# A change to a kernel

A Trainium2 kernel in raw Bass. Each change is traced through the code before it is run; then its result is given, and at the end why.

## The inputs

From the reference program:

~~~python
D_MODEL = 1024
BATCH = 1
SEQ = 256
DEPTH = 1
POOL_WINDOWS = (2, 4, 8, 16)
N_POOL_GROUPS = len(POOL_WINDOWS)
POOL_WIDTH = D_MODEL // 2
POOL_GROUP = POOL_WIDTH // N_POOL_GROUPS
N_HEADS = 4
HEAD_DIM = D_MODEL // 16
V_HEAD_DIM = 2 * HEAD_DIM
QK_WIDTH = N_HEADS * 2 * HEAD_DIM
ATTN_WIDTH = N_HEADS * V_HEAD_DIM
Q_BLOCK = 128
OFF_POOL = 0
OFF_Q = OFF_POOL + POOL_WIDTH
OFF_K = OFF_Q + QK_WIDTH
OFF_V = OFF_K + QK_WIDTH
OFF_GP = OFF_V + ATTN_WIDTH
OFF_GA = OFF_GP + D_MODEL
IN_WIDTH = OFF_GA + D_MODEL
N_GROUPS = 4
EXPERTS_PER_GROUP = 8
N_EXPERTS = N_GROUPS * EXPERTS_PER_GROUP
TOP_K = 2
D_EXPERT = D_MODEL // 2
ROW_BLOCK = 512
EPS = 1e-6
DEPTH_2 = 2
NUM_MIXERS = 4
RMS_EPS = 1e-6
ROPE_THETA = 500000.0
ATTN_BLOCK = 128
SSM_D_INNER = 2 * D_MODEL
SSM_HEAD_DIM = 64
SSM_N_HEADS = SSM_D_INNER // SSM_HEAD_DIM
SSM_D_STATE = 128
SSM_N_GROUPS = 8
SSM_CONV = 4
SSM_CHUNK = 128
SSM_BC_DIM = SSM_N_GROUPS * SSM_D_STATE
SSM_DT_MIN = 0.001
SSM_DT_MAX = 0.1
def setup_inputs(seed=0):
    out = dict(first_inputs(seed))
    for name, value in second_inputs(seed + 1).items():
        if name != "x":
            out[name + "_2"] = value
    return out
def setup_inputs(seed=0):
    import zlib
    import numpy as np
    out = dict(_drawn_inputs(seed))
    spreads = {}
    factors = {'q_norm_g': 3.627,
     'k_norm_g': 5.664,
     'lambda_k1': 8.0,
     'lambda_q2': 8.0,
     'subln_g': 6.114,
     'b_router_group': 5.578,
     'b_router_expert': 3.218,
     'norm_w_2': 2.897,
     'final_norm_w_2': 2.869,
     'ssm_conv_b_2': 3.236,
     'ssm_D_2': 7.093,
     'ssm_norm_w_2': 4.241,
     'mla_q_norm_w_2': 8.0,
     'mla_kv_norm_w_2': 8.0}
    for name, (base, spread) in spreads.items():
        noise = np.random.default_rng([zlib.crc32(name.encode()), seed]).standard_normal(out[name].shape)
        drawn = base * np.exp(spread * noise) if base else spread * noise
        out[name] = __import__('jax').numpy.asarray(drawn.astype(out[name].dtype))
    for name, factor in factors.items():
        out[name] = (out[name] * factor).astype(out[name].dtype)
    return out
~~~

## The kernel

This version passes the check below. Parts that the changes do not touch are left out, as marked.

~~~python
import math
from contextlib import ExitStack
import numpy as np
import concourse.bass as bass
from concourse import mybir
F32 = mybir.dt.float32
F32R = mybir.dt.float32r
BF16 = mybir.dt.bfloat16
I32 = mybir.dt.int32
ALU = mybir.AluOpType
ACT = mybir.ActivationFunctionType
AX_X = mybir.AxisListType.X
P = 128
T = 256
NB = T // P
D = 1024
KT = D // P
# ... lines 18 to 29 left out
SG, SR, SP_, SN = 8, 4, 64, 128
SH = SG * SR
CONV = 4
# ... lines 33 to 40 left out
PIECES_A = 48
# ... lines 42 to 46 left out
def constants():
# ... lines 48 to 58 left out
    put("ident", np.eye(P))
    put("eps", np.full((P, 1), EPS))
    put("upto", i[:, None] <= i[None, :])
    put("before", i[:, None] < i[None, :])
    put("ones", np.ones((P, P)))
# ... lines 64 to 79 left out
PARAM_WIDTHS = dict(
    g1=KT, g2=KT, gs=KT, gm=KT, pool_scale=4, qg=1, kg=1, subln=1, lam=4 * HD1, router_b=NG + NE,
    conv_w=32 * CONV, conv_b=32, dt_b=SH, a_log=SH, d_skip=SH, ssm_g=16, cq_g=3, ckv_g=2,
    router_w=KT * (NG + NE), pool_w=4 * P)
# ... lines 84 to 88 left out
def program(nc, weights, params, consts, x, final_g, out, cmap, stages="1ESM"):
    NCONST = sum(w for _, w in cmap.values())
    ctx = ExitStack()
    with ctx:
        def sbuf(name, shape, dt=F32):
            return ctx.enter_context(nc.sbuf_tensor(name, shape, dt))
        ring = sbuf("ring", [P, RING, UNIT])
# ... lines 96 to 102 stand in the diff
        work = sbuf("work", [P, 18496])
        small = sbuf("small", [P, 96])
        more32 = sbuf("more32", [1, 1], I32)
        bank = [ctx.enter_context(nc.psum_tensor(f"bank{b}", [P, 512], F32)) for b in range(8)]
        def C(name):
            o, w = cmap[name]
            return con[:, o:o + w]
        def C16(name):
            return C(name).bitcast(BF16)
# ... lines 112 to 122 left out
        def buf(at, *shape):
            return view(work, at, *shape)
        def three(ap, b):
            return ap.rearrange("p (a b) -> p a b", b=b)
# ... lines 127 to 129 left out
        def S(name):
            if name not in sems:
                sems[name] = ctx.enter_context(nc.semaphore(name))
            return sems[name]
        ident = C("ident")
        eps = C("eps")
# ... lines 136 to 138 left out
        def new_tile(pe, name):
            b = turn[0] % 8
            turn[0] += 1
            used[b] += 1
            where[name] = (b, used[b])
            if used[b] > 1:
                pe.wait_ge(drained[b], used[b] - 1)
            return bank[b]
        def is_filled(ins, name):
            ins.then_inc(filled[where[name][0]], 1)
            piece_at[name] = len(last_use)
        def wait_filled(e, name):
            e.wait_ge(filled[where[name][0]], where[name][1])
        def is_drained(ins, name):
            ins.then_inc(drained[where[name][0]], 1)
        def wait_drained(e, name):
            e.wait_ge(drained[where[name][0]], where[name][1])
        def tile(name):
            return bank[where[name][0]]
# ... lines 158 to 168 left out
        piece_at, hi_at = {}, {}
        units_used = S("units_used")
        def slot_of(n):
            return (n // 2 if n < first_b else (n - first_b) // 2) % RING
        def raw_wait(e, n):
            u = n // 2 if n < first_b else (n - first_b) // 2
            e.wait_ge((raw_a if n < first_b else raw_b)[u % RING], 16 * (u // RING + 1))
        first_b = PIECES_A if "1" in stages else 0
        first_m = first_b + (PIECES_S if "S" in stages else 0)
# ... lines 178 to 184 left out
        A_v, A_sig = buf(5184, NB, 512), buf(6208, KT, 2, T)
# ... lines 186 to 190 left out
        E_xn, E_hnT, E_xe = buf(0, NB, D), buf(2048, KT, T), buf(4096, KT, P)
# ... lines 192 to 194 left out
        XW = PASSES * NE + 2
        E_rank, E_w = buf(8448, NB, XW), buf(8448 + 2 * XW, NB, XW)
        E_t = 9000
        S_xn = buf(4096, NB, D)
        S_BT, S_CT = buf(0, SG, T), buf(2048, SG, T)
        S_junk = buf(0, 16, T)
# ... lines 201 to 207 stand in the diff
        M_kr, M_rt = buf(18240, T), buf(3584, 2, 512)
        M_z, M_kn, M_v = buf(4608, MH, T), buf(8704, MH, T), buf(12800, NB, 2048)
        M_junk = buf(8704, 4, 512)
        M_qn, M_qr = buf(0, 4, T), buf(1024, 2, T)
        M_p, M_pT = buf(1536, 3, 384), buf(2688, 2, 384)
        F_out, F_g = buf(4608, NB, D), buf(17000, D)
        ckv0, cq0 = 8, 13
        def splitter(e, limit, split):
            done = [0]
            def until(n):
                while done[0] <= min(n, limit[0] - 1):
                    split(done[0])
                    done[0] += 1
            return until
# ... lines 222 to 232 left out
        def xs_out(j, await_tile):
            n = f"xsT{j}"
            await_tile(n)
            is_drained(nc.vector.tensor_copy(S_xs[:, :, j * P:j * P + P], three(tile(n)[:, 0:T], P)), n)
        block = ctx.enter_context(nc.Block())
        @block.tensor
        def _(pe):
            def next_piece():
                n = len(last_use)
                pe.wait_ge(split_lo, n + 1)
                return n
            def piece_used(name=None, sem=None, count=0):
                if name is not None:
                    sem, count = filled[where[name][0]], where[name][1]
                last_use.append((sem, count))
            def products(out, a, b, first, last):
                for i, (p, q) in enumerate(((0, 0), (0, 1), (1, 0))):
                    m = pe.matmul(out, a[p], b[q], start=first and i == 0, stop=last and i == 2)
                return m
            def wpart(n, at, width):
                return [w[:, n % WBUFS, at:at + width] for w in (w_hi, w_lo)]
            def xpart(k, lo=0, hi=T):
                return [x_[:, k, lo:hi] for x_ in (x_hi, x_lo)]
            part_count = [0]
            def token_piece(names, n, kts, k0, kall, width, x0):
                if k0 == 0:
                    ts = [new_tile(pe, nm) for nm in names]
                    token_piece.ts = ts
                ts = token_piece.ts
                for b in range(NB):
                    for k in range(kts):
                        m = products(ts[b][:, 0:width], xpart(x0 + k0 + k, b * P, b * P + P),
                                     wpart(n, k * width, width), k0 + k == 0, k0 + k == kall - 1)
                    if k0 + kts == kall:
                        is_filled(m, names[b])
# ... lines 268 to 273 left out
            def token_tiles(names, kall, kts, width, x0):
                for k0 in range(0, kall, kts):
                    token_piece(names, next_piece(), kts, k0, kall, width, x0)
            def channels(t, c0, n, at, step, kts, x0):
                for k in range(kts):
                    m = products(t[:, c0:c0 + T], wpart(n, at + k * step, P), xpart(x0 + k), k == 0, k == kts - 1)
                return m
            def channel_tile(name, kts=KT, x0=0):
                n = next_piece()
                t = new_tile(pe, name)
                is_filled(channels(t, 0, n, 0, P, kts, x0), name)
                piece_used(name)
            def channel_pair(name, kts=KT, x0=0):
                t = new_tile(pe, name)
                n = next_piece()
# ... lines 289 to 291 left out
                n = next_piece()
                is_filled(channels(t, T, n, 0, P, kts, x0), name)
# ... lines 294 to 310 left out
            if "1" in stages:
# ... lines 312 to 323 left out
                def scores(h):
                    for m_ in range(2):
# ... lines 326 to 328 left out
                        pe.matmul(t[:, 0:384], C16("ident16"), C16("alibi")[:, h * 384:(h + 1) * 384], start=True, stop=False,
                                  skip_group_check=True)
# ... lines 331 to 385 left out
                for j in range(KT):
                    nm = f"up{j}"
# ... lines 388 to 390 left out
                    is_filled(channels(t, T, n, 4 * P, P, 4, 12), nm)
                    piece_used(nm)
                pe.wait_ge(S("mix_ready"), KT)
                for c in range(2):
                    token_tiles([f"wo{c}_{b}" for b in range(NB)], KT, 2, 512, 0)
            if "E" in stages:
# ... lines 397 to 399 left out
                t = new_tile(pe, n)
                NL = NG + NE
                for b in range(NB):
                    for k in range(KT):
                        m = pe.matmul(t[:, b * NL:(b + 1) * NL], E_hnT[:, k, b * P:b * P + P],
                                      PR("router_w")[:, k * NL:(k + 1) * NL], start=(k == 0), stop=(k == KT - 1))
                is_filled(m, n)
                n = "rank"
                t = new_tile(pe, n)
                pe.wait_ge(S("member_ready"), 1)
                mem = buf(E_t + 600, NB, NE)
                pe.matmul(t[:, 0:NE], C("before"), mem[:, 0, :], start=True, stop=True)
                pe.matmul(t[:, NE:2 * NE], C("ones"), mem[:, 0, :], start=True, stop=False)
                pe.matmul(t[:, NE:2 * NE], C("before"), mem[:, 1, :], start=False, stop=True)
                pe.matmul(t[:, 2 * NE:3 * NE], C("ones"), mem[:, 0, :], start=True, stop=False)
                is_filled(pe.matmul(t[:, 2 * NE:3 * NE], C("ones"), mem[:, 1, :], start=False, stop=True), n)
# ... lines 416 to 418 left out
                for b in range(NB):
                    for j in range(2):
                        m = pe.matmul(bank[2 * b + j][:, :], ident, res[:, b, j * 512:(j + 1) * 512],
                                      start=True, stop=False, skip_group_check=True)
# ... lines 423 to 437 left out
                with pe.Fori(0, rounds) as it:
                    for two in range(2):
# ... lines 440 to 442 left out
                        for b in range(NB):
                            m = pe.transpose(A[:, b * P:b * P + P], E_SW[:, b, :], ident)
# ... lines 445 to 461 left out
                        for k in range(4):
                            m = pe.transpose(Dk[:, k * P:k * P + P], E_hd[:, k * P:k * P + P], ident)
# ... lines 464 to 470 left out
                        for q, sem in enumerate((S("y0_out"), S("y1_out"))):
                            pe.wait_ge(sem, i + 1)
                            for b in range(NB):
                                m = pe.matmul(bank[2 * b + q][:, :], E_SWT[:, b * P:b * P + P], E_y[:, q, :],
                                              start=False, stop=False, skip_group_check=True)
                        m.then_inc(S("scattered"), 1)
                pe.wait_ge(S("moe_taken"), 4)
# ... lines 478 to 489 stand in the diff
                    n = f"xsT{j}"
                    t = new_tile(pe, n)
                    pe.wait_ge(S("conv_out"), 16 + j + 1)
                    for b in range(NB):
                        m = pe.transpose(t[:, b * P:b * P + P], S_xsT[:, j % 3, b * P:b * P + P], ident)
# ... lines 495 to 500 stand in the diff
                    token_tiles([f"z{c}_{b}" for b in range(NB)], KT, 2, 512, 0)
                    if c == 0:
                        turn_xs(14)
# ... lines 504 to 510 stand in the diff
                for i in range(2):
                    n = f"Bt{i}"
                    t = new_tile(pe, n)
                    for k in range(4):
                        m = pe.transpose(t[:, k * P:k * P + P], S_BT[:, 4 * i + k, 0:P], ident)
                    is_filled(m, n)
                for i in range(2):
                    wait_drained(pe, f"Bt{i}")
                for j in range(16):
                    wait_drained(pe, f"xsT{j}")
                def decays(i):
                    g, c = divmod(i, 2)
                    n = f"seg{i}"
# ... lines 524 to 534 stand in the diff
                    is_filled(pe.matmul(t[:, 0:P], S_BT[:, g, c * P:c * P + P], S_CT[:, g, c * P:c * P + P],
                                        start=True, stop=True), n)
                def mixes(i):
                    g, c = divmod(i, 2)
                    n = f"yd{i}"
                    t = new_tile(pe, n)
                    wait_drained(pe, f"cb{i}")
                    pe.wait_ge(S("xdt_ready"), i + 1)
                    for r in range(SR):
                        m = pe.matmul(t[:, r * SP_:(r + 1) * SP_], S_M[:, i % 2, r * P:r * P + P],
                                      S_xdt[:, i % 2, r * SP_:(r + 1) * SP_], start=True, stop=True)
                    if c == 0:
                        is_filled(m, n)
                        n = f"st{g}"
                        t = new_tile(pe, n)
# ... lines 550 to 554 left out
                    is_filled(m, n)
                for i in range(2 * SG + 1):
                    if i < 2 * SG:
# ... lines 558 to 561 left out
                for i in range(8):
                    n = f"yT{i}"
                    t = new_tile(pe, n)
                    for k in range(2):
                        for b in range(NB):
                            m = pe.transpose(t[:, k * T + b * P:k * T + b * P + P],
                                             S_xs[:, b, (2 * i + k) * P:(2 * i + k + 1) * P], ident)
                    is_filled(m, n)
# ... lines 570 to 572 left out
            if "M" in stages:
                norm_T("n4", M_xn)
                norm_T_wait("n4")
                token_tiles(["cq0", "cq1"], KT, 2, MQL, 0)
                token_tiles(["ckv0", "ckv1"], KT, 4, MKVL, 0)
# ... lines 578 to 582 left out
                t = new_tile(pe, n)
                for k in range(2):
                    for b in range(NB):
                        m = pe.transpose(t[:, k * T + b * P:k * T + b * P + P], M_ckv[:, b, k * P:k * P + P], ident)
                is_filled(m, n)
                for i, ks in enumerate(((0, 1), (2,))):
                    n = f"cqT{i}"
                    t = new_tile(pe, n)
                    for j, k in enumerate(ks):
                        for b in range(NB):
                            m = pe.transpose(t[:, j * T + b * P:j * T + b * P + P], M_cq[:, b, k * P:k * P + P], ident)
                    is_filled(m, n)
                wait_drained(pe, "ckvT0")
                for i in range(MH // 4):
                    n = next_piece()
                    for q in range(2):
                        nm = f"kn{2 * i + q}"
                        t = new_tile(pe, nm)
                        channels(t, 0, n, 4 * q * P, P, 2, ckv0)
                        is_filled(channels(t, T, n, (4 * q + 2) * P, P, 2, ckv0), nm)
                    piece_used(nm)
# ... lines 604 to 607 left out
                def queries(nm):
                    n = next_piece()
                    t = new_tile(pe, nm)
                    channels(t, 0, n, 0, P, 3, cq0)
                    is_filled(channels(t, T, n, 3 * P, P, 3, cq0), nm)
                    piece_used(nm)
                def m_scores(h):
# ... lines 615 to 619 left out
                    t = new_tile(pe, n)
# ... lines 621 to 624 left out
                    pe.matmul(t[:, 0:P], qr[:, 0:P], M_kr[lo:lo + 64, 0:P], start=False, stop=False,
                              skip_group_check=True)
                    is_filled(pe.matmul(t[:, P:384], qr[:, P:T], M_kr[lo:lo + 64, :], start=False, stop=True,
                                        skip_group_check=True), n)
# ... lines 629 to 635 left out
                def m_values(h):
# ... lines 637 to 640 left out
                    pe.matmul(t[:, 0:T], M_v[:, 0, h * P:h * P + P], pT[:, 0:T], start=True, stop=False,
                              skip_group_check=True)
                    is_filled(pe.matmul(t[:, P:T], M_v[:, 1, h * P:h * P + P], pT[:, T:384], start=False, stop=True,
                                        skip_group_check=True), n)
# ... lines 645 to 664 left out
        def _(act):
# ... lines 666 to 674 left out
            until = splitter(act, limit, split_high)
            def await_tile(name):
                until(piece_at[name] + 2)
                wait_filled(act, name)
            x_count = [0]
            def high(dst, src, **kw):
                nc.scalar.activation(dst, src, ACT.Copy, **kw).then_inc(S("x_high"), 1)
                x_count[0] += 1
                return x_count[0]
            def high_tiles(tag, gain, tiles, n_per, k0):
                for i in range(tiles):
                    n = f"{tag}{i}"
                    await_tile(n)
# ... lines 688 to 696 left out
            def take(name, dst, src, func=ACT.Copy, **kw):
                await_tile(name)
                is_drained(nc.scalar.activation(dst, src, func, **kw), name)
# ... lines 700 to 702 left out
            if "1" in stages:
                norm_stats("n1", A_xn)
                act.wait_ge(S("lam_dot"), 1)
                nc.scalar.activation(lamv[:, 2:4], lamv[:, 0:2], ACT.Exp).then_inc(S("lam_exp"), 1)
                until(1)
                high_tiles("n1_T", PR("g1"), 4, 2, 0)
                for i in range(4):
                    until(2 * i + 3)
# ... lines 711 to 719 left out
                for i in range(4):
                    n = f"sq{i}"
                    await_tile(n)
                    is_drained(nc.scalar.activation(A_sq[:, 2 * i:2 * i + 2, :], three(tile(n)[:, :], T), ACT.Sqrt,
                                                    bias=eps, scale=1.0 / HD1), n)
                def exps(h):
                    for m_ in range(2):
                        n = f"s{h}_{m_}"
                        await_tile(n)
# ... lines 729 to 732 left out
                        nc.scalar.activation(A_p[:, 2 * (h % 2) + m_, 0:P], tile(n)[:, 0:P], ACT.Exp,
                                             bias=mx[:, q:q + 1], accum_out=sm[:, q:q + 1])
                        is_drained(nc.scalar.activation(A_p[:, 2 * (h % 2) + m_, P:384], tile(n)[:, P:384], ACT.Exp,
                                                        bias=mx[:, q + 1:q + 2], accum_out=sm[:, q + 1:q + 2]), n)
# ... lines 737 to 740 left out
                for g in range(4):
                    n = f"pw{g}"
                    await_tile(n)
                    hi_at[n] = high(x_hi[:, 8 + g, :], tile(n)[:, 0:T], scale=PR("pool_scale")[:, g:g + 1])
# ... lines 745 to 750 left out
                nc.scalar.activation(rt[:, 0:8], ss[:, 0:8], ACT.Sqrt, bias=eps, scale=1.0 / P)\
                    .then_inc(S("o_rt"), 1)
                for i in range(2):
                    n = f"oT{i}"
                    await_tile(n)
                    hi_at[n] = high(x_hi[:, 12 + 2 * i:14 + 2 * i, :], three(tile(n)[:, :], T), scale=sg08)
                for j in range(KT):
                    until(piece_at[f"up{j}"] + 2)
                    act.wait_ge(S("mix_sum"), j + 1)
                    hi_at["mix", j] = high(x_hi[:, j, :], A_m32[:, j % 4, :])
                until(PIECES_A)
            if "E" in stages:
# ... lines 763 to 769 left out
                nc.scalar.activation(gap, gap, ACT.Exp).then_inc(S("route_exp"), 1)
# ... lines 771 to 773 left out
                with act.Fori(0, rounds) as it:
                    for two in range(2):
# ... lines 776 to 779 left out
                        nc.scalar.activation(E_hdT, three(Dk[:, :], P), ACT.Copy).then_inc(S("hdt_out"), 1)
                        act.wait_ge(units_used, i * PAIR_UNITS + 12)
                        nc.scalar.activation(E_y[:, 1, :], Cb[:, :], ACT.Copy).then_inc(S("y1_out"), 1)
                act.wait_ge(S("scattered"), rounds * 2)
                for b in range(NB):
                    nc.scalar.activation(res[:, b, 0:512], bank[2 * b][:, :], ACT.Copy).then_inc(S("moe_taken"), 1)
            if "S" in stages:
                if "E" in stages:
                    act.wait_ge(S("moe_taken"), 4)
                limit[0] = first_b + PIECES_S
                norm_stats("n3", S_xn)
                V = lambda k: S_dt[:, k, :]
                until(first_b + 1)
                high_tiles("n3_T", PR("gs"), 4, 2, 0)
                until(first_b + 2)
                act.wait_ge(S("dt_abs"), 1)
                link(nc.scalar.activation(V(3), V(2), ACT.Exp, scale=-1.0))
                link(nc.scalar.activation(V(11)[:, 0:SH], PR("a_log"), ACT.Exp))
                nc.scalar.activation(V(4), V(3), ACT.Ln, bias=1.0).then_inc(S("dt_ln"), 1)
                act.wait_ge(S("pad_zero"), 1)
                for j in range(32):
                    n = f"xbc{j}"
                    src = tile(n)[:, 0:T]
                    await_tile(n)
# ... lines 804 to 806 left out
                    nc.scalar.activation(S_raw[:, j % 3, 3:3 + T], src, ACT.Copy)
                    is_drained(nc.scalar.activation(S_cv[:, j % 3, :], src, ACT.Identity,
                                                    scale=PR("conv_w")[:, ch * CONV + 3:ch * CONV + 4],
                                                    bias=PR("conv_b")[:, ch:ch + 1]), n)
                    if j >= 1:
                        conv_silu(j - 1, act)
                conv_silu(31, act)
                for c in range(4):
                    for b in range(NB):
# ... lines 816 to 821 stand in the diff
                    g, c = divmod(i, 2)
                    n = f"seg{i}"
# ... lines 824 to 834 stand in the diff
                for i in range(2 * SG):
                    wait_drained(act, f"yd{i}")
                for i in range(2 * SG):
                    g, c = divmod(i, 2)
                    m = nc.scalar.activation(S_junk[:, i, :], S_xs[:, c, g * 256:(g + 1) * 256], ACT.Square,
                                             accum_out=ss[:, c * SG + g:c * SG + g + 1])
                link(m)
                nc.scalar.activation(rt[:, :], ss[:, :], ACT.Sqrt, bias=eps, scale=1.0 / 256).then_inc(S("y_rt"), 1)
                high_tiles("yT", PR("ssm_g"), 8, 2, 0)
                until(first_b + PIECES_S)
# ... lines 845 to 847 left out
            if "M" in stages:
                limit[0] = first_m + PIECES_M
                norm_stats("n4", M_xn)
                until(first_m + 1)
                high_tiles("n4_T", PR("gm"), 4, 2, 0)
                for b in range(NB):
                    n = f"cq{b}"
                    await_tile(n)
                    nc.scalar.activation(M_cq[:, b, :], tile(n)[:, 0:MQL], ACT.Copy)
                    is_drained(nc.scalar.activation(M_junk[:, b, 0:MQL], tile(n)[:, 0:MQL], ACT.Square,
                                                    accum_out=ss[:, b:b + 1]), n)
                for b in range(NB):
                    n = f"ckv{b}"
                    await_tile(n)
                    nc.scalar.activation(M_ckv[:, b, :], tile(n)[:, 0:MKVL], ACT.Copy)
                    is_drained(nc.scalar.activation(M_junk[:, 2 + b, 0:MKVL], tile(n)[:, 0:MKVL], ACT.Square,
# ... lines 864 to 866 left out
                nc.scalar.activation(rt[:, 0:2], ss[:, 0:2], ACT.Sqrt, bias=eps, scale=1.0 / MQL)
                nc.scalar.activation(rt[:, 2:4], ss[:, 2:4], ACT.Sqrt, bias=eps, scale=1.0 / MKVL)\
                    .then_inc(S("lat_rt"), 1)
                for i in range(MH // 2):
                    take(f"mz{i}", M_z[:, 2 * i:2 * i + 2, :], three(tile(f"mz{i}")[:, :], T), ACT.Silu)
                high_tiles("ckvT", PR("ckv_g"), 1, 2, ckv0)
                high_tiles("cqT", PR("cq_g"), 2, 2, cq0)
                for i in range(MH // 2):
                    take(f"kn{i}", M_kn[:, 2 * i:2 * i + 2, :], three(tile(f"kn{i}")[:, :], T))
                def q_copy(i):
                    take(f"qn{i}", M_qn[:, 2 * (i % 2):2 * (i % 2) + 2, :], three(tile(f"qn{i}")[:, :], T))
                def o_high(h):
                    until(piece_at[f"mo{h}"] + 2)
                    wait_drained(act, f"mo{h}")
                    hi_at["g", h] = high(x_hi[:, h, :], M_z[:, h, :])
                q_copy(0)
                for h in range(MH):
                    n = f"ms{h}"
                    await_tile(n)
# ... lines 886 to 889 left out
                    nc.scalar.activation(M_p[:, h % 3, 0:P], tile(n)[:, 0:P], ACT.Exp, scale=MSCALE,
                                         bias=mx[:, q:q + 1], accum_out=sm[:, q:q + 1])
                    is_drained(nc.scalar.activation(M_p[:, h % 3, P:384], tile(n)[:, P:384], ACT.Exp, scale=MSCALE,
                                                    bias=mx[:, q + 1:q + 2], accum_out=sm[:, q + 1:q + 2]), n)
# ... lines 894 to 901 left out
                until(first_m + PIECES_M)
# ... lines 903 to 913 left out
        def _(dve):
# ... lines 915 to 922 left out
            until = splitter(dve, limit, split_low)
            def await_tile(name):
                until(piece_at[name] + 2)
                wait_filled(dve, name)
# ... lines 927 to 930 left out
            def low_tiles(tag, gain, tiles, n_per, k0):
                for i in range(tiles):
                    n = f"{tag}{i}"
                    await_tile(n)
# ... lines 935 to 940 left out
                    is_drained(m, n)
# ... lines 942 to 947 left out
            def norm_out(tag, dst, gain):
                for i in range(KT // 2):
                    n = f"{tag}_T{i}"
                    wait_filled(dve, n)
                    is_drained(v.tensor_tensor(dst[:, 2 * i:2 * i + 2, :], three(tile(n)[:, :], T),
                                               PR(gain)[:, 2 * i:2 * i + 2].unsqueeze(2).to_broadcast([P, 2, T]),
                                               ALU.mult), n)
            def residual(tag):
                for c in range(2):
                    for b in range(NB):
                        n = f"{tag}{c}_{b}"
                        await_tile(n)
                        dst = res[:, b, c * 512:(c + 1) * 512]
                        is_drained(v.tensor_tensor(dst, tile(n)[:, :], dst, ALU.add), n)
# ... lines 962 to 967 left out
            if "1" in stages:
# ... lines 969 to 983 left out
                for j in range(8):
                    n = f"qk{j}"
                    await_tile(n)
                    is_drained(v.tensor_copy(A_qk[:, j, :], tile(n)[:, 0:T]), n)
# ... lines 988 to 1005 left out
                def maxima(h):
                    for m_ in range(2):
                        n = f"s{h}_{m_}"
                        await_tile(n)
# ... lines 1010 to 1029 left out
                def probs_out(h):
                    n = f"at{h}"
                    await_tile(n)
                    if h >= 2:
                        wait_filled(dve, f"o{h - 2}")
                    is_drained(v.tensor_copy(A_aT[:, h % 2, :], tile(n)[:, 0:384]), n)
                def o_out(h):
                    n = f"o{h}"
                    await_tile(n)
                    is_drained(v.tensor_copy(A_o[:, :, h * P:h * P + P], three(tile(n)[:, 0:T], P)), n)
# ... lines 1040 to 1047 left out
                for g in range(4):
                    n = f"pw{g}"
                    await_tile(n)
                    is_drained(low(n, x_lo[:, 8 + g, :], tile(n)[:, 0:T], PR("pool_scale")[:, g:g + 1],
# ... lines 1052 to 1058 left out
                for i in range(2):
                    n = f"oT{i}"
                    await_tile(n)
                    sl = slice(12 + 2 * i, 14 + 2 * i)
                    is_drained(low(n, x_lo[:, sl, :], three(tile(n)[:, :], T), sg08, x_hi[:, sl, :], hi_at[n]), n)
# ... lines 1064 to 1067 left out
                for j in range(KT):
                    n = f"up{j}"
                    await_tile(n)
                    if j >= 2:
                        dve.wait_ge(S("mix_sum"), j - 1)
                    is_drained(v.tensor_tensor(three(A_gt[:, j % 2, :], T), three(tile(n)[:, :], T), A_sig[:, j, :, :],
# ... lines 1074 to 1078 left out
            if "E" in stages:
# ... lines 1080 to 1092 left out
                is_drained(v.tensor_tensor(lg, three(tile(n)[:, 0:NB * NL], NL),
# ... lines 1094 to 1106 left out
                link(v.tensor_tensor(le.rearrange("p b (g e) -> p b g e", e=EPG),
                                     lg[:, :, NG:NL].rearrange("p b (g e) -> p b g e", e=EPG),
                                     g1h.unsqueeze(3).to_broadcast([P, NB, NG, EPG]), ALU.add))
# ... lines 1110 to 1122 left out
                v.tensor_tensor(e1, e1, c3.to_broadcast([P, NB, NE]), ALU.mult)
                link(v.tensor_tensor(e2, e2, c2.to_broadcast([P, NB, NE]), ALU.mult))
# ... lines 1125 to 1130 left out
                link(v.tensor_scalar(rk, three(tile(n)[:, 0:2 * NE], NE), 1.0, None, ALU.add))
                link(v.tensor_tensor(rk, rk, mem, ALU.mult))
                is_drained(v.tensor_reduce(cm, cnt, AX_X, ALU.max), n)
# ... lines 1134 to 1146 left out
                def picks(e):
                    bc = [P, NB, 2, SLOTS]
                    v.tensor_tensor(E_S.rearrange("p b (j s) -> p b j s", s=SLOTS),
                                    C("slot").unsqueeze(1).unsqueeze(1).to_broadcast(bc),
                                    E_rank[:, :, e].unsqueeze(3).to_broadcast(bc), ALU.is_equal)\
                        .then_inc(S("pick_ready"), 1)
                def weighted(e):
                    bc = [P, NB, 2, SLOTS]
                    v.tensor_tensor(E_SW.rearrange("p b (j s) -> p b j s", s=SLOTS),
                                    E_S.rearrange("p b (j s) -> p b j s", s=SLOTS),
                                    E_w[:, :, e].unsqueeze(3).to_broadcast(bc), ALU.mult)\
                        .then_inc(S("weight_ready"), 1)
                def tokens_out(half, sem):
                    v.tensor_tensor(E_xe[:, 4 * half:4 * half + 4, :], three(A[:, :], P),
                                    g2[:, 4 * half:4 * half + 4].unsqueeze(2).to_broadcast([P, 4, P]), ALU.mult)\
                        .then_inc(sem, 1)
                picks(slice(0, 2))
                dve.wait_ge(S("pick_ready"), 1)
                weighted(slice(0, 2))
# ... lines 1166 to 1187 left out
                        v.tensor_copy(E_y[:, 0, :], B[:, :]).then_inc(S("y0_out"), 1)
                dve.wait_ge(S("scattered"), rounds * 2)
                for b in range(NB):
                    v.tensor_copy(res[:, b, 512:D], bank[2 * b + 1][:, :]).then_inc(S("moe_taken"), 1)
            if "S" in stages:
                if "E" in stages:
# ... lines 1194 to 1203 stand in the diff
                                           PR("dt_b").unsqueeze(1).to_broadcast([P, NB, SH]), ALU.add), n)
                wait_drained(dve, n)
                link(v.tensor_scalar(V(2), V(0), -1.0, None, ALU.mult))
                v.tensor_tensor(V(2), V(2), V(0), ALU.max).then_inc(S("dt_abs"), 1)
                dve.wait_ge(S("dt_abs"), 1)
                link(v.tensor_scalar(V(0), V(0), 0.0, None, ALU.max))
                until(piece_at["xbc0"] + 1)
                dve.wait_ge(S("dt_ln"), 1)
                link(v.tensor_scalar(V(5), V(3), 1.0, None, ALU.add))
                link(v.tensor_scalar(V(5), V(5), 1.0, None, ALU.subtract))
                link(v.tensor_scalar(V(6), V(5), 0.0, None, ALU.is_equal))
                link(v.tensor_tensor(V(5), V(5), V(6), ALU.add))
                link(v.reciprocal(V(5), V(5)))
                link(v.tensor_tensor(V(5), V(5), V(4), ALU.mult))
                link(v.tensor_tensor(V(5), V(5), V(6), ALU.add))
                link(v.tensor_tensor(V(5), V(5), V(3), ALU.mult))
                link(v.tensor_tensor(V(0), V(0), V(5), ALU.add))
                v.scalar_tensor_tensor(out=three(V(1), SH), in0=three(V(0), SH), scalar=-1.0,
                                       in1=V(11)[:, 0:SH].unsqueeze(1).to_broadcast([P, NB, SH]),
                                       op0=ALU.mult, op1=ALU.mult).then_inc(S("a_decay"), 1)
                dve.wait_ge(S("a_decay"), 1)
# ... lines 1225 to 1230 stand in the diff
                    wait_drained(dve, f"xbc{j}")
                    for k in range(3):
                        m = v.scalar_tensor_tensor(out=S_cv[:, j % 3, :], in0=S_raw[:, j % 3, k:k + T],
                                                   scalar=PR("conv_w")[:, ch * CONV + k:ch * CONV + k + 1],
                                                   in1=S_cv[:, j % 3, :], op0=ALU.mult, op1=ALU.add)
                        if k < 2:
                            link(m)
                    m.then_inc(S("conv_sum"), 1)
                    if j >= 18:
                        xs_out(j - 18, await_tile)
                xs_out(14, await_tile)
                xs_out(15, await_tile)
                for c in range(4):
                    until(piece_at[f"z{c}_1"])
                n = "acum"
                await_tile(n)
                ac = tile(n)
                v.tensor_copy(V(5)[:, 0:SH], ac[:, SH:2 * SH])
                link(v.tensor_scalar(V(7), ac[:, 0:64], -1.0, None, ALU.mult))
                is_drained(v.tensor_tensor(V(5)[:, SH:64], ac[:, 64:96], V(7)[:, 0:SH], ALU.add), n)
                dve.wait_ge(drained[where[n][0]], where[n][1])
                v.tensor_copy(V(6), V(5)).then_inc(S("acum_out"), 1)
                for i in range(2):
                    n = f"Bt{i}"
                    wait_filled(dve, n)
                    is_drained(v.tensor_copy(S_Bt[:, 4 * i:4 * i + 4, :], three(tile(n)[:, :], P)), n)
                def m_mul(i):
                    n = f"cb{i}"
                    await_tile(n)
                    wait_drained(dve, f"seg{i}")
                    if i >= 2:
                        wait_filled(dve, f"yd{i - 2}")
                    m = v.tensor_tensor(three(S_M[:, i % 2, :], P), three(S_E[:, i % 2, :], P),
                                        tile(n)[:, 0:P].unsqueeze(1).to_broadcast([P, SR, P]), ALU.mult)
                    is_drained(m, n)
                def y_add(i):
                    g, c = divmod(i, 2)
# ... lines 1268 to 1271 left out
                    if c == 1:
                        ea = V(8)[:, g * SR:(g + 1) * SR].unsqueeze(2).to_broadcast([P, SR, SP_])
                        link(v.tensor_tensor(three(S_yo, SP_), three(tile(n)[:, 256:512], SP_), ea, ALU.mult))
# ... lines 1275 to 1278 left out
                    is_drained(v.tensor_tensor(dst, dst, S_z[:, c, g * 256:(g + 1) * 256], ALU.mult), n)
                for i in range(2 * SG + 1):
                    if i < 2 * SG:
# ... lines 1282 to 1286 left out
                for c in range(NB):
                    y8 = three(S_xs[:, c, :], 256)
                    v.tensor_tensor(y8, y8, rs[:, c * SG:(c + 1) * SG].unsqueeze(2).to_broadcast([P, SG, 256]),
# ... lines 1290 to 1292 left out
            if "M" in stages:
# ... lines 1294 to 1296 left out
                rope = three(C("rope"), T)
                def rotate(n, k):
                    await_tile(n)
                    is_drained(v.tensor_tensor(three(M_rt[:, k, :], T), three(tile(n)[:, :], T), rope, ALU.mult), n)
# ... lines 1301 to 1306 left out
                until(piece_at["cq0"] + 1)
                until(piece_at["ckv0"] + 2)
# ... lines 1309 to 1316 left out
                for i in range(MH // 2):
                    until(piece_at[f"mz{i}"] + 2)
                low_tiles("ckvT", PR("ckv_g"), 1, 2, ckv0)
                low_tiles("cqT", PR("cq_g"), 2, 2, cq0)
                for j in range(4):
                    for b in range(NB):
                        n = f"mv{j}_{b}"
                        await_tile(n)
                        is_drained(v.tensor_copy(M_v[:, b, j * 512:(j + 1) * 512], tile(n)[:, :]), n)
                def m_max(h):
                    n = f"ms{h}"
                    await_tile(n)
# ... lines 1329 to 1341 left out
                def m_pT(h):
                    n = f"mpt{h}"
                    await_tile(n)
                    if h >= 2:
                        wait_filled(dve, f"mo{h - 2}")
                    is_drained(v.tensor_copy(M_pT[:, h % 2, :], tile(n)[:, 0:384]), n)
                def m_o(h):
                    n = f"mo{h}"
                    await_tile(n)
                    is_drained(v.tensor_tensor(M_z[:, h, :], tile(n)[:, 0:T], M_z[:, h, :], ALU.mult), n)
                def g_low(h):
                    dve.wait_ge(S("x_high"), hi_at["g", h])
                    v.tensor_tensor(x_lo[:, h, :], M_z[:, h, :], x_hi[:, h, :].bitcast(F32), ALU.subtract)\
# ... lines 1355 to 1381 left out
        def _(pool):
            g_ = nc.gpsimd
            if "1" in stages:
                W = UPAD + T
                for g, w in enumerate(POOL_WINDOWS):
                    wait_drained(pool, f"u{g}")
                    src, d = A_u[:, g, :], 1
                    for k in range(g + 1):
# ... lines 1390 to 1395 left out
                        m = g_.tensor_tensor(dst[:, lo:W], src[:, lo:W], src[:, lo - d:W - d], ALU.add)
                        m.then_inc(S("pool_part"), 1)
                        src, d = dst, 2 * d
                for j in range(KT):
                    wait_drained(pool, f"up{j}")
                    if j >= 4:
                        pool.wait_ge(S("mix_ready"), j - 3)
# ... lines 1403 to 1412 stand in the diff
                    if i >= 2:
                        wait_filled(pool, f"yd{i - 2}")
                    hs = slice(c * SH + g * SR, c * SH + (g + 1) * SR)
                    g_.tensor_tensor(three(S_xdt[:, i % 2, :], SP_), xs,
                                     S_dt[:, 0, hs].unsqueeze(2).to_broadcast(bc), ALU.mult)\
                        .then_inc(S("xdt_ready"), 1)
                    if c == 0:
# ... lines 1420 to 1425 stand in the diff
                    if i >= 1:
                        wait_drained(pool, f"yd{i - 1}")
# ... lines 1428 to 1433 stand in the diff
                for i in range(MH // 2):
                    wait_drained(pool, f"qr{i}")
                    if i >= 2:
                        wait_filled(pool, f"ms{2 * i - 3}")
                    g_.tensor_tensor(M_qr[:, i % 2, :], M_rt[:, i % 2, 0:T], M_rt[:, i % 2, T:512], ALU.add)\
                        .then_inc(S("qrope_ready"), 1)
        @block.sync
        def _(sp):
# ... lines 1442 to 1479 left out
            for u in range((pieces_b + 1) // 2):
                if u < RING and "E" in stages:
                    sp.wait_ge(units_used, rounds * R2 + (u - RING + 1))
                if u >= RING:
                    slot_split(first_b + 2 * (u - RING + 1))
# ... lines 1485 to 1518 left out
    before = np.stack(pieces)
# ... lines 1520 to 1557 left out
    after = np.stack(pieces)
# ... lines 1559 to 1591 left out
~~~

## The check

Each version is built for the chip and then run in the instruction-level simulator with its race detector on. The run must end, and the outputs must be finite and agree with the reference within bounds. A version can fail by a data race, a semaphore race, a deadlock, NaN or inf, wrong values, a read of memory that it has not written, or a refusal by the build. The simulator fills memory that was never written with NaN and refuses most reads of bytes that still belong to an earlier tile.

## Change 1, to the kernel above

~~~diff
--- before.py
+++ after.py
@@ -96,7 +96,8 @@
         w_hi, w_lo = sbuf("w_hi", [P, WBUFS, PIECE], F32R), sbuf("w_lo", [P, WBUFS, PIECE], F32R)
         x_hi, x_lo = sbuf("x_hi", [P, 16, T], F32R), sbuf("x_lo", [P, 16, T], F32R)
         a_hi, a_lo = sbuf("a_hi", [P, 2 * SH], F32R), sbuf("a_lo", [P, 2 * SH], F32R)
-        upto = sbuf("upto_r", [P, P], F32R)
+        neg_hi, neg_lo = sbuf("neg_hi", [P, 2 * SH], F32R), sbuf("neg_lo", [P, 2 * SH], F32R)
+        upto, ones = sbuf("upto_r", [P, P], F32R), sbuf("ones_r", [P, P], F32R)
         con = sbuf("con", [P, NCONST])
         par = sbuf("par", [P, NPARAM])
         res = sbuf("res", [P, NB, D])
@@ -201,7 +202,8 @@
         S_xs, S_z = buf(4096, NB, 2048), buf(8192, NB, 2048)
         S_raw, S_cv, S_xsT = buf(12288, 3, 260), buf(13068, 3, T), buf(13836, 3, T)
         S_E, S_M = buf(12288, 2, 512), buf(13312, 2, 512)
-        S_dt = buf(14604, 12, 64)
+        S_dt, S_dtT = buf(14604, 12, 64), buf(15372, T)[0:SH, :]
+        S_tri = [x_[:, 0:4, :].rearrange("p (a b) t -> p a (b t)", a=2) for x_ in (x_hi, x_lo)]
         S_xdt, S_xde = buf(15372, 2, 256), buf(15884, 256)
         S_Bt, S_st, S_yo, S_xd = buf(16140, SG, P), buf(17164, 2, 256), buf(17676, 256), buf(17932, 256)
         M_xn, M_cq, M_ckv = buf(0, NB, D), buf(2048, NB, MQL), buf(2816, NB, MKVL)
@@ -478,12 +480,10 @@
             if "S" in stages:
                 norm_T("n3", S_xn)
                 norm_T_wait("n3")
-                nm, n = "dt", next_piece()
+                nm, n = "dtT", next_piece()
                 t = new_tile(pe, nm)
-                for b in range(NB):
-                    for k in range(KT):
-                        m = products(t[:, b * SH:(b + 1) * SH], xpart(k, b * P, b * P + P), wpart(n, k * SH, SH),
-                                     k == 0, k == KT - 1)
+                for k in range(KT):
+                    m = products(t[0:SH, 0:T], wpart(n, k * SH, SH), xpart(k), k == 0, k == KT - 1)
                 is_filled(m, nm)
                 piece_used(nm)
                 def turn_xs(j):
@@ -495,6 +495,14 @@
                     is_filled(m, n)
                 for j in range(32):
                     channel_tile(f"xbc{j}")
+                    if j == 0:
+                        n = "dt"
+                        t = new_tile(pe, n)
+                        wait_drained(pe, "dtT")
+                        for b in range(NB):
+                            m = pe.transpose(t[:, b * SH:(b + 1) * SH], S_dtT[:, b * P:b * P + P],
+                                             ident[0:SH, 0:SH])
+                        is_filled(m, n)
                     if j >= 18:
                         turn_xs(j - 18)
                 for c in range(4):
@@ -504,7 +512,7 @@
                         turn_xs(15)
                 n = "acum"
                 t = new_tile(pe, n)
-                pe.wait_ge(S("a_decay"), 3)
+                pe.wait_ge(S("a_decay"), 5)
                 av = S_dt[:, 1, :]
                 pe.matmul(t[:, 0:64], C("upto"), av, start=True, stop=True)
                 is_filled(pe.matmul(t[:, 64:96], C("ones"), av[:, 0:SH], start=True, stop=True), n)
@@ -524,11 +532,14 @@
                     t = new_tile(pe, n)
                     pe.matmul(t[:, :], C16("ident16"), C16("future").unsqueeze(1).to_broadcast([P, SR, P]), start=True,
                               stop=False, skip_group_check=True)
-                    for r in range(SR):
-                        h = c * SH + g * SR + r
-                        for a in (a_hi, a_lo):
-                            m = pe.matmul(t[:, r * P:r * P + P], a[:, h:h + 1].to_broadcast([P, P]), upto[:, :],
-                                          start=False, stop=(r == SR - 1 and a is a_lo), skip_group_check=True)
+                    hs = slice(c * SH + g * SR, c * SH + (g + 1) * SR)
+                    for a in (neg_hi, neg_lo):
+                        pe.matmul(t[:, :], upto[:, :], a[:, hs].unsqueeze(2).to_broadcast([P, SR, P]),
+                                  start=False, stop=False, skip_group_check=True)
+                    for k in range(2):
+                        pe.wait_ge(S(("tri_hi", "tri_lo")[k]), i + 1)
+                        m = pe.matmul(t[:, :], ones[:, :], S_tri[k][:, i % 2, :], start=False, stop=(k == 1),
+                                      skip_group_check=True)
                     is_filled(m, n)
                     n = f"cb{i}"
                     t = new_tile(pe, n)
@@ -816,6 +827,19 @@
                         n = f"z{c}_{b}"
                         take(n, S_z[:, b, c * 512:(c + 1) * 512], tile(n)[:, :], ACT.Silu)
                 until(piece_at["acum"] + 2)
+                def tri_low(i):
+                    g, c = divmod(i, 2)
+                    if i >= 2:
+                        wait_filled(act, f"seg{i - 2}")
+                    for r in range(SR):
+                        h = c * SH + g * SR + r
+                        m = nc.scalar.activation(S_tri[1][:, i % 2, r * P:r * P + P], C("upto"), ACT.Copy,
+                                                 scale=a_lo[:, h:h + 1].bitcast(F32))
+                    m.then_inc(S("tri_lo"), 1)
+                act.wait_ge(S("a_decay"), 5)
+                wait_filled(act, "z3_1")
+                tri_low(0)
+                tri_low(1)
                 act.wait_ge(S("acum_out"), 1)
                 nc.scalar.activation(V(8), V(5), ACT.Exp).then_inc(S("decay_exp"), 1)
                 for i in range(2 * SG):
@@ -824,11 +848,9 @@
                     await_tile(n)
                     if i >= 2:
                         wait_drained(act, f"cb{i - 2}")
-                    for r in range(SR):
-                        h = c * SH + g * SR + r
-                        m = nc.scalar.activation(S_E[:, i % 2, r * P:r * P + P], tile(n)[:, r * P:r * P + P], ACT.Exp,
-                                                 bias=V(7)[:, h:h + 1])
-                    is_drained(m, n)
+                    is_drained(nc.scalar.activation(S_E[:, i % 2, :], tile(n)[:, :], ACT.Exp), n)
+                    if i + 2 < 2 * SG:
+                        tri_low(i + 2)
                     if c == 0:
                         wait_filled(act, f"st{g}")
                         is_drained(nc.scalar.activation(S_st[:, g % 2, :], tile(f"st{g}")[:, 0:256], ACT.Copy), f"st{g}")
@@ -1194,10 +1216,14 @@
                     dve.wait_ge(S("moe_taken"), 4)
                 limit[0] = first_b + PIECES_S
                 norm_apply("n3", S_xn)
-                v.tensor_copy(upto[:, :], C("upto")).then_inc(S("upto_ready"), 1)
+                v.tensor_copy(upto[:, :], C("upto"))
+                v.tensor_copy(ones[:, :], C("ones"))
                 low_tiles("n3_T", PR("gs"), 4, 2, 0)
                 v.memset(S_raw[:, :, 0:3], 0.0).then_inc(S("pad_zero"), 1)
                 V = lambda k: S_dt[:, k, :]
+                n = "dtT"
+                await_tile(n)
+                is_drained(v.tensor_copy(S_dtT, tile(n)[0:SH, 0:T]), n)
                 n = "dt"
                 await_tile(n)
                 is_drained(v.tensor_tensor(three(V(0), SH), three(tile(n)[:, 0:64], SH),
@@ -1225,6 +1251,9 @@
                 v.tensor_copy(a_hi[:, :], V(1)).then_inc(S("a_decay"), 1)
                 dve.wait_ge(S("a_decay"), 2)
                 v.tensor_tensor(a_lo[:, :], V(1), a_hi[:, :].bitcast(F32), ALU.subtract).then_inc(S("a_decay"), 1)
+                dve.wait_ge(S("a_decay"), 3)
+                for a, neg in ((a_hi, neg_hi), (a_lo, neg_lo)):
+                    v.tensor_scalar(neg[:, :], a[:, :].bitcast(F32), -1.0, None, ALU.mult).then_inc(S("a_decay"), 1)
                 for j in range(32):
                     ch = (j + 16) % 32
                     until(piece_at[f"xbc{j}"] + 2)
@@ -1403,10 +1432,21 @@
                     g_.tensor_tensor(A_m32[:, j % 4, :], A_gt[:, j % 2, 0:T], A_gt[:, j % 2, T:2 * T], ALU.add)\
                         .then_inc(S("mix_sum"), 1)
             if "S" in stages:
-                pool.wait_ge(S("decay_exp"), 1)
+                pool.wait_ge(S("a_decay"), 5)
                 for j in range(16):
                     wait_drained(pool, f"xsT{j}")
                 bc = [P, SR, SP_]
+                def tri_high(i):
+                    g, c = divmod(i, 2)
+                    if i >= 2:
+                        wait_filled(pool, f"seg{i - 2}")
+                    hs = slice(c * SH + g * SR, c * SH + (g + 1) * SR)
+                    g_.tensor_tensor(three(S_tri[0][:, i % 2, :], P), C("upto").unsqueeze(1).to_broadcast([P, SR, P]),
+                                     a_hi[:, hs].bitcast(F32).unsqueeze(2).to_broadcast([P, SR, P]), ALU.mult)\
+                        .then_inc(S("tri_hi"), 1)
+                wait_filled(pool, "z3_1")
+                tri_high(0)
+                tri_high(1)
                 for i in range(2 * SG):
                     g, c = divmod(i, 2)
                     xs = three(S_xs[:, c, g * 256:(g + 1) * 256], SP_)
@@ -1420,6 +1460,8 @@
                         pool.wait_ge(S("xdt_ready"), i + 1)
                         if g >= 1:
                             wait_filled(pool, f"st{g - 1}")
+                        else:
+                            pool.wait_ge(S("decay_exp"), 1)
                         g_.tensor_tensor(three(S_xde, SP_), three(S_xdt[:, i % 2, :], SP_),
                                          S_dt[:, 8, SH + g * SR:SH + (g + 1) * SR].unsqueeze(2).to_broadcast(bc),
                                          ALU.mult).then_inc(S("xde_ready"), 1)
@@ -1428,6 +1470,8 @@
                     g_.tensor_tensor(three(S_xd, SP_), xs,
                                      PR("d_skip")[:, g * SR:(g + 1) * SR].unsqueeze(2).to_broadcast(bc), ALU.mult)\
                         .then_inc(S("xd_ready"), 1)
+                    if i + 2 < 2 * SG:
+                        tri_high(i + 2)
             if "M" in stages:
                 wait_drained(pool, "kr")
                 g_.tensor_tensor(M_kr, M_rt[:, 1, 0:T], M_rt[:, 1, T:512], ALU.add).then_inc(S("krope_ready"), 1)
~~~

### Trace

1. Diff hunks in order.
 - Tensors: adds `neg_hi`, `neg_lo` ([128,64] F32R) and `ones` ([128,128] F32R), 1 KiB per partition in all.
 - Views: `S_dtT` (work 15372..15628, partitions 0..31) and `S_tri` over `x_hi`/`x_lo` slots 0..3 as [P,2,512].
 - PE dt: a transposed product into tile `dtT`, [32,256].
 - PE xbc loop: after `xbc0`, tile `dt` made by two transposes, waiting for `dtT` drained.
 - PE acum: `a_decay` target 3 becomes 5.
 - PE decays: four per-head pairs replaced by two `neg` and two `S_tri` products, with `tri_hi`/`tri_lo` waits.
 - ACT: `tri_low`, waits on `a_decay` 5 and `z3_1`; one Exp per segment without bias.
 - DVE: `ones` copied, `upto_ready` increment removed, `dtT` drained to `S_dtT`, then `dt` awaited.
 - DVE: two `neg` writes, each incrementing `a_decay`.
 - Pool: `a_decay` 5 in place of `decay_exp`, `tri_high`, and `decay_exp` at the first `xde`.

2. Shapes of the dt product. `t[0:SH, 0:T]` is [32,256]; the stationary part is 32 columns of a weight piece and the moving part is `xpart(k)` of 256 columns. 256 fp32 values are 1 KiB, inside one 2 KiB bank. The transposes take [32,128] with `ident[0:SH, 0:SH]` and write [128,32] at columns 0 and 32. All start at partition 0. Legal and sized correctly.

3. Is `S_dtT` clobbered by `S_xdt`, also at 15372? Pool's `S_xdt` write follows `pool.wait_ge(S("a_decay"), 5)`. DVE reaches that count only after draining `dt`, whose transposes read `S_dtT`. `S_dt` ends at 14604 + 12·64 = 15372, so there is no overlap below. This closes.

4. Counts of `a_decay`: `V(1)` gives 1, `a_hi` 2, `a_lo` 3, the two `neg` writes 4 and 5. DVE waits for 3 before reading `a_lo`. PE, ACT and Pool wait for 5. These agree.

5. `S_tri` against the x products: `wait_filled(pool, "z3_1")` and the same on ACT. In `token_piece` the b = 1 products come last, and `is_filled(m, names[b])` is on the last one. The Trainium skill states that matmuls complete in program order, so every read of x slots 0..3 by xbc and z is over. First trips: tri 0 and 1 fill halves 0 and 1. Trip i+2 waits for `seg{i}`, the last reader of its half; i = 13 issues trip 15, and i = 14 and 15 issue none. Later `yT` writes of `x_hi`/`x_lo` follow tiles filled after all seg products. This closes.

6. Could the tri chain cycle? PE's seg 2 needs Pool's `tri_high(2)`, at the end of Pool trip 0, after `xd(0)`. Pool trip 1 has `wait_drained(pool, f"yd{i - 1}")` before trip 3's tri. Of the loop over `range(2 * SG + 1)` the call lines are left out, but the extra trip points to decays one step ahead of mixes, so mixes 0 is issued before decays 3. No cycle shows from the printed lines.

7. Next, the split bookkeeping of the moved `dt`. `is_filled` sets `piece_at[name] = len(last_use)`. With F for `first_b`, the dt weights are piece F, and `is_filled(m, "dtT")` comes before `piece_used`, so `piece_at["dtT"]` = F. Then `last_use` has F+1 entries. `channel_tile("xbc0")` takes piece F+1, fills, and calls `piece_used`: F+2 entries. Only then is `dt` filled, so `piece_at["dt"]` = F+2. Formerly it was F.

8. What does DVE do with that? `await_tile("dtT")` runs `until(F+2)`, so low pieces F..F+2 are split. PE can run `dtT` and `xbc0` (pieces F and F+1). DVE drains `dtT`. Then `await_tile("dt")` runs `until(piece_at["dt"] + 2)` = `until(F+4)`: pieces F+3 and F+4 must be split low before `wait_filled` on `dt`.

9. Can ACT supply the high halves of F+3 and F+4? ACT in this stage runs `until(first_b + 1)`, then `high_tiles("n3_T", ...)`, whose tiles have `piece_at` F (filled before any piece of the stage) and so run `until(F+2)`. Then come `until(first_b + 2)` and `act.wait_ge(S("dt_abs"), 1)`. ACT has split F..F+2 and stops there. The next split call is in the xbc loop, after that wait.

10. Who raises `dt_abs`? Only DVE: `v.tensor_tensor(V(2), V(2), V(0), ALU.max).then_inc(S("dt_abs"), 1)`, after the `dt` add and thus after `until(F+4)`. So ACT waits for DVE beyond `dt`, while DVE must first split F+3.

11. Does `split_low` of a piece truly need ACT's `split_high` of it? Its body is left out. The printed `next_piece` waits only on `split_lo` at n + 1 and then hands both `w_hi` and `w_lo` to the products, so that count must also vouch for the high half. The printed x counterpart subtracts `x_hi` from the source after waiting for `x_high`. The low weight half is the remainder after the high half. Hence DVE cannot split F+3 before ACT has. The following context line `until(piece_at["xbc0"] + 1)` is F+2 too, matching ACT's bound; the new `dt` index is two pieces past it.

12. Could a free weight buffer or another path break the cycle? No: ACT's instruction order is fixed, and F+3 is not split high until `dt_abs` is 1. `limit` is F + `PIECES_S` and does not clip F+4, since xbc alone has 32 pieces. The cycle is ACT on `dt_abs`, DVE on the high half of F+3, and it exists on every schedule.

13. Remaining places. A leftover wait on `upto_ready` would hang too, but none is printed. `upto` and `ones` are written before `a_decay` counts on DVE, and PE waits for 5 before the segs. The seg sum is the future bias, plus the prefix at the column, minus the prefix at the row, which replaces the removed `V(7)` bias. No value fault shows.

14. Weighing: shapes, counts and x reuse hold. The one fault found is the moved `dt` tile's `piece_at`, which makes DVE ask for two further weight pieces while ACT is parked on `dt_abs`. It is certain once stage S begins, before any tri access. The remaining doubt is the unprinted body of `split_low`. The forecast is a deadlock.

Verdict before the run: it deadlocks (chance of passing: 6 in 100).

### Result

The version deadlocked.

~~~text
DeadlockException: Deadlock detected!
simulate(): machine quiescent with 15 timeline(s) still parked — deadlock:
  Core 0: DVE waits for ACT, ACT waits for DVE.
  The program has branches, so an instruction said to be still to come may never run.
  Core 0: DVE is stuck at I-6992 (TensorTensor, kernel.py:943): split_hi (Sem132) is 51 and must be >= 52. ACT I-5355 (Activation, kernel.py:684) would ad
~~~

## Trying a fix

Steps 7 to 10 found this. With `first_b` = 48, ACT's three splits F to F+2 leave `split_hi` at 51; DVE's `until(F+4)` for `dt` needs 52 for piece F+3. The message is cut at ACT. The repair: wait for `dt` without further splits.

~~~diff
--- before.py
+++ after.py
@@ -1226,5 +1226,5 @@
                 is_drained(v.tensor_copy(S_dtT, tile(n)[0:SH, 0:T]), n)
                 n = "dt"
-                await_tile(n)
+                wait_filled(dve, n)
                 is_drained(v.tensor_tensor(three(V(0), SH), three(tile(n)[:, 0:64], SH),
                                            PR("dt_b").unsqueeze(1).to_broadcast([P, NB, SH]), ALU.add), n)
~~~

`await_tile("dtT")` already splits F to F+2, enough for `dtT` and `xbc0`, which precede the `dt` transposes. DVE can then raise `dt_abs`, and ACT goes on to F+3; the later `until(piece_at["xbc0"] + 1)` asks for nothing new. The tile's fill and drain counts stay. The remaining risk is a fault this early stop hid: the `S_tri` reuse or the new segment products. Both appear ordered by `seg` and `tri` waits, so a pass is likely. Chance of passing: 82 in 100.

The patched version passed the check.

The pass confirms that the `dt` wait was the deadlock and that the change's other hunks, run together, meet the check; none was tested alone. The patched version was not run on a chip. The patch cures the cycle: `wait_filled` still orders DVE's read after the `dt` transposes, and the dropped splits of F+3 and F+4 come in the xbc loop. It gives up only DVE's look-ahead at that point and no part of the change.

## Why change 1 failed

The deciding rule comes from the code and the message: the low split of a piece waits for its high split, so DVE may not ask, before raising a signal, for a piece that ACT splits only after that signal.

Before the change `piece_at["dt"]` was F, and `until(F+2)` matched ACT's `until(first_b + 2)`. A chip would hang as well, since the Trainium skill's page on debugging hangs lists an unsatisfiable set of semaphore waits as a cause; not run.

The trace in hindsight. The forecast of a deadlock was right. Steps 7 to 10 decided it.

Step 11 inferred the unprinted body of `split_low` from `next_piece`, and step 9 took `piece_at` of the `n3_T` tiles from unprinted lines; the message's `split_hi` count settles both doubts. Step 6 guessed at unprinted call lines for the tri chain; the patched version, which leaves those lines unchanged, passed, so no cycle arose there.

To carry over. When a tile is filled later in a stream of weight pieces, recompute the piece index that its consumer must prepare up to, and check that the partner engine prepares those pieces before it waits for any signal that the consumer raises only after that preparation.
